# A change to a kernel

A Trainium2 kernel in Tile. Each change is traced through the code before it is run; then its result is given, and at the end why.

## The inputs

From the reference program:

~~~python
D_MODEL = 1024
BATCH = 1
SEQ = 512
DEPTH = 2
N_MIXERS = 2
N_ATTN_LAYERS = (DEPTH + 1) // 2
N_SSM_LAYERS = DEPTH // 2
HEAD_DIM = 64
ATTN_HEADS = D_MODEL // HEAD_DIM
ATTN_GROUPS = ((128, 1), (512, 4), (2048, 16))
N_ATTN_GROUPS = len(ATTN_GROUPS)
ATTN_WIDTH = ATTN_HEADS * HEAD_DIM
QKV_WIDTH = N_ATTN_GROUPS * 3 * ATTN_WIDTH
ALIBI_MAX_BIAS = 8.0
NEG_INF = -1e30
SSM_WIDTH = D_MODEL
SSM_GROUP_CH = 16
SSM_GROUPS = SSM_WIDTH // SSM_GROUP_CH
SSM_STATE = 64
SSM_DIRS = 2
SSM_DT_MIN = 1e-3
SSM_DT_MAX = 1e-1
FFN_HIDDEN = -(-8 * D_MODEL // (3 * 256)) * 256
NORM_EPS = 1e-6
kernel_name = "hybrid_dilated_attn_s5_encoder"
_drawn_inputs = setup_inputs
def setup_inputs(seed: int = 0) -> dict:
    key = jax.random.key(seed)
    ks = jax.random.split(key, 22)
    f32 = jnp.float32
    na, ns = N_ATTN_LAYERS, N_SSM_LAYERS
    g, p, c = SSM_GROUPS, SSM_STATE, SSM_GROUP_CH
    resid = (2 * DEPTH) ** -0.5
    def normal(k, shape, scale):
        return jax.random.normal(k, shape, f32) * scale
    def gain(k, shape):
        return 1.0 + 0.05 * jax.random.normal(k, shape, f32)
    return {
        "x": normal(ks[0], (BATCH, SEQ, D_MODEL), 1.0),
        "attn_norm": gain(ks[1], (na, D_MODEL)),
        "w_qkv": normal(ks[2], (na, D_MODEL, QKV_WIDTH), D_MODEL ** -0.5),
        "w_attn_out": normal(ks[3], (na, ATTN_WIDTH, D_MODEL), ATTN_WIDTH ** -0.5 * resid),
        "ssm_norm": gain(ks[4], (ns, D_MODEL)),
        "w_ssm_in": normal(ks[5], (ns, D_MODEL, SSM_WIDTH), D_MODEL ** -0.5),
        "a_re": -0.5 + 0.05 * jax.random.uniform(ks[6], (ns, SSM_DIRS, g, p), f32, -1.0, 1.0),
        "a_im": math.pi * jnp.arange(p, dtype=f32) + 0.05 * normal(ks[7], (ns, SSM_DIRS, g, p), 1.0),
        "log_dt": jax.random.uniform(ks[8], (ns, SSM_DIRS, g), f32,
                                     math.log(SSM_DT_MIN), math.log(SSM_DT_MAX)),
        "b_re": normal(ks[9], (ns, SSM_DIRS, g, p, c), (2 * c) ** -0.5),
        "b_im": normal(ks[10], (ns, SSM_DIRS, g, p, c), (2 * c) ** -0.5),
        "c_re": normal(ks[11], (ns, SSM_DIRS, g, c, p), p ** -0.5),
        "c_im": normal(ks[12], (ns, SSM_DIRS, g, c, p), p ** -0.5),
        "d_skip": normal(ks[13], (ns, SSM_WIDTH), 1.0),
        "w_glu": normal(ks[14], (ns, SSM_WIDTH, 2 * D_MODEL), SSM_WIDTH ** -0.5 * resid),
        "ffn_norm": gain(ks[15], (DEPTH, D_MODEL)),
        "w_ffn_in": normal(ks[16], (DEPTH, D_MODEL, 2 * FFN_HIDDEN), D_MODEL ** -0.5),
        "w_ffn_out": normal(ks[17], (DEPTH, FFN_HIDDEN, D_MODEL), FFN_HIDDEN ** -0.5 * resid),
        "final_norm": gain(ks[18], (D_MODEL,)),
    }
def setup_inputs(seed=0):
    import zlib
    import numpy as np
    out = dict(_drawn_inputs(seed))
    spreads = {}
    factors = {'attn_norm': 5.09,
     'ssm_norm': 32.164,
     'a_re': 200.0,
     'a_im': 2.877,
     'log_dt': 2.951,
     'b_re': 12.016,
     'b_im': 12.035,
     'c_re': 11.878,
     'c_im': 11.79,
     'ffn_norm': 4.906}
    for name, (base, spread) in spreads.items():
        noise = np.random.default_rng([zlib.crc32(name.encode()), seed]).standard_normal(out[name].shape)
        drawn = base * np.exp(spread * noise) if base else spread * noise
        out[name] = __import__('jax').numpy.asarray(drawn.astype(out[name].dtype))
    for name, factor in factors.items():
        out[name] = (out[name] * factor).astype(out[name].dtype)
    return out
~~~

## The kernel

This version passes the check below. Parts that the changes do not touch are left out, as marked.

~~~python
from contextlib import ExitStack
import numpy as np
import concourse.bass as bass
import concourse.tile as tile
from concourse import mybir
F32 = mybir.dt.float32
F32R = mybir.dt.float32r
ACTF = mybir.ActivationFunctionType
ALU = mybir.AluOpType
PSUM = bass.MemoryType.PSUM
P = 128
S = 512
D = 1024
KT = D // P
# ... lines 15 to 21 left out
def consts():
# ... lines 23 to 28 left out
        for T in range(2):
# ... lines 30 to 47 left out
    part = np.arange(128)
# ... lines 49 to 53 left out
def fv(ap):
    return ap.bitcast(F32)
class WStream:
# ... lines 57 to 60 left out
        self.lo_engine = k.nc.vector
# ... lines 62 to 80 left out
    def split_to(self, n):
        nc = self.k.nc
        while self.ns <= min(n, len(self.units) - 1):
            w = self.raw.pop(self.ns)
            a, b = w.shape[1], w.shape[2]
            hi = self.pool.tile([P, 1024], F32R, tag="whi", name="whi")
            lo = self.pool.tile([P, 1024], F32R, tag="wlo", name="wlo")
            hv, lv = (t[:, 0:a * b] for t in (hi, lo))
            wv = w.rearrange("p a b -> p (a b)")
            if self.ns in self.swap:
                src = w.rearrange("p a (g c) -> p a c g", c=16)
                h4, l4 = (t.rearrange("p (a c g) -> p a c g", a=a, c=16) for t in (hv, lv))
                nc.scalar.activation(out=h4, in_=src, func=ACTF.Copy)
                self.lo_engine.tensor_tensor(out=l4, in0=src, in1=fv(h4), op=ALU.subtract)
            else:
                nc.scalar.activation(out=hv, in_=wv, func=ACTF.Copy)
                self.lo_engine.tensor_tensor(out=lv, in0=wv, in1=fv(hv), op=ALU.subtract)
            self.hl[self.ns] = tuple(t.rearrange("p (a b) -> p a b", a=a) for t in (hv, lv))
            self.ns += 1
    def get(self, ahead=None):
        n = self.n
        self.n += 1
        self.load_to(n + self.la)
        self.split_to(n + (self.sa if ahead is None else ahead))
        return self.hl.pop(n)
# ... lines 106 to 130 left out
    def tile(self, shape, dt, tag, name):
        pool, tag = self.pools[self.n % len(self.pools)]
        self.n += 1
        return pool.tile(shape, dt, tag=tag, name=name)
# ... lines 135 to 140 left out
class Tables:
# ... lines 142 to 144 left out
        self.nc, self.a, self.ident, self.pool = k.nc, a, ident, pool
        self.rho, self.spare, self.ext = rho, [], None
# ... lines 147 to 153 left out
        self.z, self.C = {}, {}
# ... lines 155 to 160 left out
    def t(self, n, shape, bufs=1, tag=None):
# ... lines 162 to 170 left out
    def exp(self, x, out, em1=None):
        V = self.V
# ... lines 173 to 175 left out
        t, t2 = self.ext
        sc = [t[:, 128 * i:128 * i + n[0]] for i in range(4)]
        xc, nf, r, p = sc
        V.tensor_scalar(out=xc, in0=x, scalar1=-87.0, scalar2=88.0, op0=ALU.max, op1=ALU.min)
        V.tensor_scalar(out=nf, in0=xc, scalar1=self.LOG2E, scalar2=self.MAGIC, op0=ALU.mult, op1=ALU.add)
        V.tensor_scalar(out=nf, in0=nf, scalar1=self.MAGIC, scalar2=None, op0=ALU.subtract)
        V.scalar_tensor_tensor(out=r, in0=nf, scalar=-0.693359375, in1=xc, op0=ALU.mult, op1=ALU.add)
        V.scalar_tensor_tensor(out=r, in0=nf, scalar=2.12194440e-4, in1=r, op0=ALU.mult, op1=ALU.add)
        f = [1.0, 1.0 / 2, 1.0 / 6, 1.0 / 24, 1.0 / 120, 1.0 / 720, 1.0 / 5040]
        V.tensor_scalar(out=p, in0=r, scalar1=f[6], scalar2=None, op0=ALU.mult)
# ... lines 186 to 188 left out
        V.tensor_scalar(out=ii, in0=nf, scalar1=127.0, scalar2=8388608.0, op0=ALU.add, op1=ALU.mult)
# ... lines 190 to 193 left out
        V.scalar_tensor_tensor(out=out, in0=p, scalar=1.0, in1=p2, op0=ALU.add, op1=ALU.mult)
    def sincos(self, x, s, c, cm1):
        V = self.V
# ... lines 197 to 202 left out
        V.tensor_scalar(out=k_, in0=x, scalar1=1.0 / two_pi, scalar2=self.MAGIC, op0=ALU.mult, op1=ALU.add)
        V.tensor_scalar(out=k_, in0=k_, scalar1=self.MAGIC, scalar2=None, op0=ALU.subtract)
        V.scalar_tensor_tensor(out=r, in0=k_, scalar=-P1, in1=x, op0=ALU.mult, op1=ALU.add)
        V.scalar_tensor_tensor(out=r, in0=k_, scalar=-P2, in1=r, op0=ALU.mult, op1=ALU.add)
        V.scalar_tensor_tensor(out=r, in0=k_, scalar=-P3, in1=r, op0=ALU.mult, op1=ALU.add)
        V.tensor_scalar(out=r, in0=r, scalar1=0.25, scalar2=None, op0=ALU.mult)
        V.tensor_tensor(out=y2, in0=r, in1=r, op=ALU.mult)
        fs = [-1.0 / 6, 1.0 / 120, -1.0 / 5040, 1.0 / 362880]
        fc = [-1.0 / 2, 1.0 / 24, -1.0 / 720, 1.0 / 40320, -1.0 / 3628800]
        V.tensor_scalar(out=p, in0=y2, scalar1=fs[3], scalar2=None, op0=ALU.mult)
        for f in fs[2::-1]:
            V.scalar_tensor_tensor(out=p, in0=p, scalar=f, in1=y2, op0=ALU.add, op1=ALU.mult)
        V.scalar_tensor_tensor(out=s, in0=p, scalar=1.0, in1=r, op0=ALU.add, op1=ALU.mult)
        V.tensor_scalar(out=p, in0=y2, scalar1=fc[4], scalar2=None, op0=ALU.mult)
        for f in fc[3::-1]:
            V.scalar_tensor_tensor(out=p, in0=p, scalar=f, in1=y2, op0=ALU.add, op1=ALU.mult)
        V.tensor_scalar(out=c, in0=p, scalar1=1.0, scalar2=None, op0=ALU.add)
# ... lines 220 to 225 left out
    def loads(self):
        nc, a = self.nc, self.a
        self.ld = self.pool.tile([P, 512], F32, tag="tm2", name="ld")[0:64, 0:256].rearrange("p (i d s) -> p i d s", i=2, d=2)
# ... lines 229 to 241 left out
    def params(self):
        nc = self.nc
        ops = []
        V = self.V = Later(nc.vector, ops)
        ps = self.psb.tile([P, 2, 64], F32, tag="b", name="aps2")
# ... lines 247 to 249 left out
        are, aim, dt = (ps_[:, 64 * i:64 * i + 64] for i in range(3))
# ... lines 251 to 254 left out
        V.tensor_tensor(out=zz[:, 0:64], in0=are, in1=dt, op=ALU.mult)
        V.tensor_scalar(out=zz[:, 64:128], in0=zz[:, 0:64], scalar1=8.0, scalar2=None, op0=ALU.mult)
# ... lines 257 to 260 left out
        V.tensor_tensor(out=th[:, 0:64], in0=aim, in1=dt, op=ALU.mult)
# ... lines 262 to 276 left out
        V.tensor_tensor(out=pw[0][:, 0, :], in0=ez[:, 0:64], in1=cs[:, 0:64], op=ALU.mult)
        V.tensor_tensor(out=pw[1][:, 0, :], in0=ez[:, 0:64], in1=sn[:, 0:64], op=ALU.mult)
        t1 = self.scratch("pt1", 512)
        t1, t2, iv, lm1 = t1[:, 0:256], t1[:, 256:320], t1[:, 320:384], t1[:, 384:448]
        V.tensor_tensor(out=lm1, in0=em[:, 0:64], in1=cs[:, 0:64], op=ALU.mult)
        V.tensor_tensor(out=lm1, in0=lm1, in1=cm[:, 0:64], op=ALU.add)
        V.tensor_tensor(out=iv, in0=are, in1=are, op=ALU.mult)
        V.tensor_tensor(out=t2, in0=aim, in1=aim, op=ALU.mult)
        V.tensor_tensor(out=iv, in0=iv, in1=t2, op=ALU.add)
        V.reciprocal(out=iv, in_=iv)
# ... lines 287 to 315 left out
        self.Z = self.t("Z", [2, 4, 15, 16])
# ... lines 317 to 333 left out
        ps = self.psb.tile([P, 2, 128], F32, tag="b", name="cps")
        for i in range(2):
            nc.tensor.transpose(ps[:, i, :], ct[:, i].rearrange("p d s -> p (d s)"), self.ident)
        self.C[T] = self.t("C", [2, 8, 16], 2)
        nc.scalar.activation(out=self.C[T].rearrange("p i g c -> p i (g c)"), in_=ps, func=ACTF.Copy)
    def elem_ph(self, T, i):
# ... lines 340 to 343 left out
        lo = [self.AB[:, j, :, 0, 8 * T:8 * T + 8].rearrange("p k (g o) -> p g o k", o=1).to_broadcast(sh) for j in range(2)]
        hi = [self.AB[:, j, :, 1, 8 * T:8 * T + 8].rearrange("p k (g o) -> p g k o", o=1).to_broadcast(sh) for j in range(2)]
# ... lines 346 to 356 left out
        nc, V = self.nc, self.nc.vector
# ... lines 358 to 372 left out
    def elem_out(self, T, s):
        tt = self.nc.gpsimd.tensor_tensor
        g0 = 8 * T + 4 * s
        C = self.C[T][:, :, 4 * s:4 * s + 4]
# ... lines 377 to 382 left out
    def elem_z(self, T, s, i):
        nc = self.nc
        B, C = self.B[T, s], self.C[T][:, :, 4 * s:4 * s + 4]
# ... lines 386 to 392 left out
        ps = self.psb.tile([P, 2, 2, 128], F32, tag="b", name="tps")
# ... lines 394 to 399 left out
        ps = self.psb.tile([P, 240], F32, tag="b", name="eps")
# ... lines 401 to 422 left out
    def pieces(self):
# ... lines 424 to 433 left out
        for T in range(KT):
# ... lines 435 to 452 left out
def build(tc, a, out):
# ... lines 454 to 462 left out
    def qk_units(p, lo=0, hi=7):
# ... lines 464 to 484 left out
    for half in range(2):
# ... lines 486 to 494 left out
        for part in range(2):
# ... lines 496 to 505 left out
    LATE = range(4, KT)
# ... lines 507 to 516 left out
    with ExitStack() as ctx:
        left = ctx.enter_context(tc.tile_pool(name="const", bufs=1, side="left"))
        wpool = ctx.enter_context(tc.tile_pool(name="w", bufs=3, side="left"))
        right = ctx.enter_context(tc.tile_pool(name="hT", bufs=1, side="right"))
        ctx.enter_context(tc.manual_schedule())
        ws = WStream(k, units, swap, wpool, 3, 2)
# ... lines 523 to 527 left out
        ident = cst[:, 1032:1160]
# ... lines 529 to 536 left out
        def norm_tile(pool, i, m, src_psum=None):
            src = hT[m] if src_psum is None else src_psum
            hi = pool.tile([P, S], F32R, tag=f"hi{m}", name=f"xhi{m}")
            lo = pool.tile([P, S], F32R, tag=f"lo{m}", name=f"xlo{m}")
# ... lines 541 to 563 left out
        Xp = xs.enter_context(tc.tile_pool(name="X", bufs=1, side="right"))
# ... lines 565 to 568 left out
        at, atp = ExitStack(), ExitStack()
        ap_ = at.enter_context(tc.tile_pool(name="attn", bufs=1, side="left"))
        pss = atp.enter_context(tc.tile_pool(name="pss", bufs=2, space=PSUM))
        pst = atp.enter_context(tc.tile_pool(name="pst", bufs=2, space=PSUM))
# ... lines 573 to 591 left out
        for g, r0 in ((a["ssm_norm"], 0), (a["ffn_norm"], 8)):
# ... lines 593 to 596 left out
        def gain_cols(i):
            n, c0 = (8, 24)[i], (0, 8)[i]
            gp = pst.tile([P, S], F32, tag="pt", name="gtp")[:, 0:n]
# ... lines 600 to 659 left out
        def gemm_a(X, dst, wl=None, ks=range(KT), start=True, stop=True, hook=None):
            hi, lo = wl if wl is not None else ws.get()
            ks = list(ks)
            for kt in ks:
                if hook and kt == hook[0]:
                    hook[1]()
                for j, (w, x) in enumerate(((hi, X[kt][0]), (hi, X[kt][1]), (lo, X[kt][0]))):
                    nc.tensor.matmul(dst, w[:, kt, :], x, start=(start and kt == ks[0] and j == 0),
                                     stop=(stop and kt == ks[-1] and j == 2))
                bg.tick(3 * MM)
# ... lines 670 to 681 left out
                ps = pool.tile([P, S], F32, tag=tag, name="gps")
# ... lines 683 to 745 left out
        def emit_v(blk):
            for g in (1, 2):
                V = ap_.tile([P, 4, 4, 2, 64], F32R, tag=f"VB{g}", name=f"VB{g}")
                ps = [psg.tile([P, 2, 256], F32, tag="g", name="vps") for _ in range(2)]
                wl = [ws.get(), ws.get(ahead=1)]
                for rp in range(2):
                    for half in range(2):
                        hi, lo = wl[half]
# ... lines 754 to 763 left out
                        if rp == 1 and half == 0 and (g == 1 or blk == 0):
                            ws.split_to(ws.n + 1)
                    for r in (2 * rp, 2 * rp + 1):
                        pv = ps[rp][:, r % 2, :].rearrange("p (h e) -> p h e", e=64)
                        nc.scalar.activation(out=V[:, r, :, 0, :], in_=pv, func=ACTF.Copy, scale=rsc[:, r:r + 1])
                        nc.vector.scalar_tensor_tensor(out=V[:, r, :, 1, :], in0=pv, scalar=rsc[:, r:r + 1],
                                                       in1=fv(V[:, r, :, 0, :]), op0=ALU.mult, op1=ALU.subtract)
                if g == 2 and blk:
                    ws.split_to(ws.n + 1)
# ... lines 773 to 784 left out
        def sc1(h, bp):
            c = head(h)
            p, e = h // 2, h % 2
            QA, QB, QL = qk[p]["Q"]
# ... lines 789 to 804 left out
        def sc2(p, rp):
            cc = [head(2 * p + e) for e in range(2)]
            q = qk[p]
            pp = [pss.tile([P, 2, 256], F32, tag="s", name="sps") for e in range(2)]
            for j in range(2):
                r = 2 * rp + j
                cs = slice(r * 128, (r + 1) * 128)
                for i, (nq, nk) in enumerate((("q2", "k2"), ("q3", "k3"))):
                    for e in range(2):
                        rows = slice(64 * e, 64 * e + 64)
                        nc.tensor.matmul(pp[e][:, j, 128 * i:128 * i + 128], q[nq][rows, cs], q[nk][rows, cs],
                                         start=True, stop=True)
            for e, c in enumerate(cc):
                for j in range(2):
                    r = 2 * rp + j
                    nc.vector.tensor_tensor_reduce(out=c.P2[:, r, :], in0=pp[e][:, j, :], in1=dist23,
# ... lines 821 to 830 left out
        def weigh(h, part):
# ... lines 832 to 834 left out
            if part == 0:
# ... lines 836 to 840 left out
            elif part == 1:
                for k_ in range(2):
                    o = slice(4 * k_, 4 * k_ + 4)
                    nc.vector.tensor_tensor(out=w[:, o], in0=st[:, 16 + 4 * (1 - k_):20 + 4 * (1 - k_)], in1=st[:, o], op=ALU.subtract)
                nc.vector.tensor_scalar(out=w, in0=w, scalar1=80.0, scalar2=None, op0=ALU.min)
                nc.scalar.activation(out=w, in_=w, func=ACTF.Exp)
            elif part == 2:
# ... lines 848 to 854 left out
            else:
                for j in range(4):
                    nc.scalar.activation(out=c.P1[:, j, :], in_=c.P1[:, j, :], func=ACTF.Copy, scale=w[:, j:j + 1])
        def tr(h, t):
            c = head(h)
            ps = pst.tile([P, S], F32, tag="pt", name="ptp")
            if t < 2:
                pv = ps.rearrange("p (t r b i) -> p t r b i", t=2, r=4, b=2)
                for u in range(2):
                    m = 2 * t + u
                    bs = ((m, 1), (m + 1, 0)) if m < 3 else ((0, 0), (3, 1))
                    for x, (b, half) in enumerate(bs):
                        nc.tensor.transpose(pv[:, u, :, x, :], c.P1[:, b, half * 128:half * 128 + 128], ident)
            else:
                for u in range(2):
                    r = 2 * (t - 2) + u
                    for g in range(2):
                        nc.tensor.transpose(ps[:, u * 256 + g * 128:u * 256 + g * 128 + 128],
                                            c.P2[:, r, g * 128:g * 128 + 128], ident)
            PT = ap_.tile([P, 2, S], F32R, tag="PT", name="PT", bufs=3)
            nc.scalar.activation(out=PT[:, 0, :], in_=ps, func=ACTF.Copy)
            nc.vector.tensor_tensor(out=PT[:, 1, :], in0=ps, in1=fv(PT[:, 0, :]), op=ALU.subtract)
            c.PT[t] = PT
        def pv(h, t):
# ... lines 879 to 883 left out
            PT = c.PT.pop(t)
# ... lines 885 to 901 left out
            if t == 1:
                t1 = t1x[64 * e:64 * e + 64]
                nc.scalar.activation(out=t1, in_=c.o[64:128, :, 0:256], func=ACTF.Copy)
                nc.vector.tensor_tensor(out=t1, in0=c.o[0:64, :, 256:512], in1=t1, op=ALU.add)
                nc.vector.tensor_tensor(out=oT[p][64 * e:64 * e + 64, :].rearrange("p (b c) -> p b c", b=2),
                                        in0=c.o[0:64, :, 0:256], in1=t1, op=ALU.add)
# ... lines 908 to 912 left out
        def W(h):
            return [(c, lambda i=i: weigh(h, i)) for i, c in enumerate((1500, 1000, 1500, 1200))]
# ... lines 915 to 917 left out
        def mix(x, y):
            n = min(len(x), len(y))
            return [p for q in zip(x, y) for p in q] + x[n:] + y[n:]
        def scores(h):
            w, x = W(h), A(h + 1)
            v = W(h + 1)
            return A(h) + [w[0], x[0], w[1], x[1], w[2], v[0], w[3], v[1]]
        def values(h):
            return mix(B(h), W(h + 1)[2:]) + B(h + 1)
        spans = [[], [], scores(0) + values(0), scores(2) + values(2), scores(4), values(4), scores(6) + values(6),
                 scores(8), values(8), scores(10) + values(10), scores(12), values(12) + A(14)[0::2],
                 A(14)[1::2] + W(14)[:1] + A(15)]
        for st, pieces in zip(plan, spans):
            if st[0] == "qk":
                bg.span(pieces, 24 * MM * (st[3] - st[2]))
                emit_qk(*st[1:])
            else:
                bg.span(pieces, 96 * MM)
# ... lines 936 to 938 left out
        def sq_add(m, acc):
            sq = Yp.tile([P, S], F32, tag="sq", name="sq", bufs=1)
            if m == 0:
                nc.gpsimd.tensor_tensor(out=acc, in0=hT[m], in1=hT[m], op=ALU.mult)
            else:
                nc.gpsimd.tensor_tensor(out=sq, in0=hT[m], in1=hT[m], op=ALU.mult)
                nc.gpsimd.tensor_tensor(out=acc, in0=acc, in1=sq, op=ALU.add)
        def rs_begin(acc, pool, tag):
            ps = pool.tile([P, S], F32, tag=tag, name="msps")
            for r in range(4):
                nc.tensor.matmul(ps[:, r:r + 1], acc[:, r * 128:(r + 1) * 128], ones, start=True, stop=True)
            r_ = left.tile([P, 4], F32, tag="rcol", name="rcol", bufs=2)
            rs_col(ps[:, 0:4], r_)
            return r_
        def rs_end(r_, pool, tag):
            rB = left.tile([P, S], F32, tag="rsB", name="rsB2", bufs=1)
            rs_bcast(pool, tag, r_, rB)
            return rB
        XO = {}
        def xo(m, eng):
            hi = Xp.tile([P, S], F32R, tag=f"hi{m}", name=f"ohi{m}")
            lo = Xp.tile([P, S], F32R, tag=f"lo{m}", name=f"olo{m}")
            nc.scalar.activation(out=hi, in_=oT[m], func=ACTF.Copy)
            eng.tensor_tensor(out=lo, in0=oT[m], in1=fv(hi), op=ALU.subtract)
            XO[m] = (hi, lo)
        w, v = W(14), W(15)
        tailp = [w[1], v[0], w[2], v[1], w[3]] + values(14)
        for m in range(KT - 1):
            xo(m, nc.gpsimd if m else nc.vector)
            if m < 5:
                tailp.pop(0)[1]()
        first = []
        bg.span(tailp, 4 * (KT - 1) * 3 * MM - 3500)
        for m in range(4):
            wl = ws.get(ahead=min(1, 3 - m))
            ps = (psg, psg, pss, pss)[m].tile([P, S], F32, tag="ggss"[m], name="aps")
            if m == 0:
                for i, parts in enumerate((((0, 0), (1, 0)), ((0, 1),))):
                    for kt in range(KT - 1):
                        if (i, kt) == (0, 2):
                            after()
                        for w, x in parts:
                            nc.tensor.matmul(ps, wl[w][:, kt, :], XO[kt][x], start=(i, kt, w) == (0, 0, 0), stop=False)
                        bg.tick((2 - i) * MM)
            else:
                gemm_a(XO, ps, wl=wl, ks=range(KT - 1), stop=False)
            if m + 3 < 4:
                wk = ap_.tile([P, S], F32R, tag="q2", name="wk", bufs=2)[:, 0:256].rearrange("p (l c) -> p l c", l=2)
                for l in range(2):
                    nc.gpsimd.tensor_copy(wk[:, l, :], fv(wl[l][:, KT - 1, :]))
                wl = [wk[:, l:l + 1, :] for l in range(2)]
            first.append((wl, ps))
        bg.span([], 1)
        xo(KT - 1, nc.vector)
        for wl, ps in first:
            for j, (w, x) in enumerate(((0, 0), (0, 1), (1, 0))):
                nc.tensor.matmul(ps, wl[w][:, wl[w].shape[1] - 1, :], XO[KT - 1][x], start=False, stop=(j == 2))
        at.close()
        Yp = ctx.enter_context(tc.tile_pool(name="Y", bufs=1, side="left"))
        f0 = ExitStack()
        acc = Yp.tile([P, S], F32, tag="acc", name="acc", bufs=1)
        tbx = ExitStack()
        tb = tbx.enter_context(tc.tile_pool(name="tab", bufs=1, side="left"))
        dram = ctx.enter_context(tc.tile_pool(name="dram", bufs=1, space=bass.MemoryType.DRAM))
        tabs = Tables(k, a, cst, ident, tb, dram, left.tile([P, 64], F32, name="rho"))
        tabs.loads()
        total = (KT - 5) * 24 * MM - 48 * MM + 2 * (HALF * 2 * 24 + KT * HALF * 3) * MM * 0.925
        Y = []
        for m in range(KT):
            if m == 4:
                atp.close()
                psf = Cycle(((psg, "g"),) * 2 + ((f0.enter_context(tc.tile_pool(name="psf", bufs=2, space=PSUM)), "f"),) * 2)
                psb = f0.enter_context(tc.tile_pool(name="psb", bufs=2, space=PSUM))
                tabs.ptm = f0.enter_context(tc.tile_pool(name="ptm", bufs=1, space=PSUM))
                tabs.pbb = f0.enter_context(tc.tile_pool(name="pbb", bufs=1, space=PSUM))
                tabs.psb = psb
                bg.span(tabs.pieces(), total)
            if m < 4:
                ps = first[m][1]
                ws.split_to(ws.n + min(m, 1))
            else:
                ps = psf.tile([P, S], F32, tag="f", name="aps")
                bg.hold = m == KT - 1
                gemm_a(XO, ps)
                bg.hold = False
            nc.vector.tensor_tensor(out=hT[m], in0=ps, in1=hT[m], op=ALU.add)
            Y.append(norm_tile(Yp, 1, m))
            sq_add(m, acc)
        os_.close()
        xs.close()
        def ffn_in(hp, ep, psp, X, st, lo_, hi_, off, hid, pool_mult):
            def evac(j, gp, up):
                rB = st["rB"]
                g = ep.tile([P, S], F32, tag="g", name="g", bufs=2)
                u = ep.tile([P, S], F32, tag="u", name="u", bufs=2)
                nc.vector.tensor_tensor(out=g, in0=gp, in1=rB, op=ALU.mult)
                nc.scalar.activation(out=g, in_=g, func=ACTF.Silu)
                nc.vector.tensor_tensor(out=u, in0=up, in1=rB, op=ALU.mult)
                eng = nc.gpsimd if pool_mult else nc.vector
                eng.tensor_tensor(out=u, in0=u, in1=g, op=ALU.mult)
                hi = hp.tile([P, S], F32R, tag=f"hh{j - off}", name="hh")
                lo = hp.tile([P, S], F32R, tag=f"hl{j - off}", name="hl")
                nc.scalar.activation(out=hi, in_=u, func=ACTF.Copy)
                nc.vector.tensor_tensor(out=lo, in0=u, in1=fv(hi), op=ALU.subtract)
                hid[j] = (hi, lo)
            late = []
            for j in range(lo_, hi_):
                gp = psp.tile([P, S], F32, tag="f", name="gps2")
                if st["rB"] is None and not late:
                    up = psp.tile([P, S], F32, tag="f", name="ups")
                    both = [(ws.get(ahead=1), gp), (ws.get(ahead=1), up)]
                    bg.hold = True
                    for wl, o in both:
                        gemm_a(X, o, wl=wl, ks=range(KT - 1), stop=False)
                    r_ = rs_begin(*st["acc"])
                    for wl, o in both:
                        gemm_a(X, o, wl=wl, ks=[KT - 1], start=False)
                    bg.hold = False
                    late.append((j, gp, up))
                    continue
                def finish():
                    st["rB"] = rs_end(r_, *st["acc"][1:])
                    evac(*late.pop())
                gemm_a(X, gp, hook=(2, finish) if late else None)
                up = psp.tile([P, S], F32, tag="f", name="ups")
                gemm_a(X, up)
                evac(j, gp, up)
        def silu_state(acc, pool, tag):
            return {"rB": None, "acc": (acc, pool, tag)}
        hp0 = f0.enter_context(tc.tile_pool(name="hid0", bufs=1, side="right"))
        e0 = f0.enter_context(tc.tile_pool(name="e0", bufs=1, side="right"))
        st = silu_state(acc, psb, "b")
        hid = {}
        Z = []
        acc2 = Yp.tile([P, S], F32, tag="acc", name="acc2", bufs=1)
        ld = {}
        tbx2 = []
        def load_tab(T, *names):
            for n in names:
                shape, src = {"Ti": ([8, 2, 128], tabs.TinD[T]), "ph": ([2, S], tabs.PhD[T]), "Bt": ([2, 8, 128], tabs.BD[T]),
                              "Mt": ([8, 128], tabs.MD[T].rearrange("l c g x -> (l c) g x"))}[n]
                t = tbx2[0].tile([P] + shape, F32, tag=n, name=n, bufs=2)
                nc.sync.dma_start(out=t, in_=src)
                ld.setdefault(T, {})[n] = t
        stx = ExitStack()
        for half in range(2):
            ffn_in(hp0, e0, psf, Y, st, half * HALF, (half + 1) * HALF, half * HALF, hid, False)
            for m in range(KT):
                ps = psf.tile([P, S], F32, tag="f", name="fps")
                hs_ = [hid[half * HALF + i] for i in range(HALF)]
                gemm_a(hs_[:8], ps, stop=False)
                gemm_a(hs_[8:], ps, ks=range(HALF - 8), start=False)
                if half == 0:
                    nc.vector.tensor_tensor(out=hT[m], in0=ps, in1=hT[m], op=ALU.add)
                else:
                    t = e0.tile([P, S], F32, tag="g", name="hn", bufs=2)
                    nc.vector.tensor_tensor(out=t, in0=ps, in1=hT[m], op=ALU.add)
                    nc.scalar.activation(out=hT[m].rearrange("p (h r j) -> p r h j", h=2, r=4),
                                         in_=t.rearrange("p (r j h) -> p r h j", h=2, r=4), func=ACTF.Copy)
                    Z.append(norm_tile(Yp, 2, m))
                    sq_add(m, acc2)
                if half == 1 and m == 3:
                    bg.span([], 1)
                    tbx.close()
                    tbx2.append(stx.enter_context(tc.tile_pool(name="stab", bufs=1, side="left")))
                if half == 1 and m >= 3 and m < 7:
                    load_tab((m - 3) // 2, *(("Mt", "Bt"), ("Ti", "ph"))[m % 2])
        f0.close()
# ... lines 1107 to 1114 stand in the diff
        for t in Us:
            nc.vector.memset(t[:, :, 0:1], 0.0)
            nc.vector.memset(t[:, :, 65:66], 0.0)
        rr = [sp.tile([P, 8, 64], F32, name=f"rr{i}") for i in range(2)]
        for t in rr:
            nc.vector.memset(t[:, :, 0:1], 0.0)
        xs_ = {}
        vt = {}
        def s_v(T, g):
            Ti = ld[T]["Ti"]
            U = Us[T % 3]
            if g == 0:
                vt[T] = pV.tile([P, 2, 8, 64], F32, tag="V", name="V")
            V = vt[T]
            us_ = (U[:, g, 0:64], bass.AP(tensor=U.tensor, offset=U.offset + 66 * g + 65, ap=[list(U.ap[0]), [-1, 64]]))
            for ri in range(2):
                for d in range(2):
                    nc.tensor.matmul(V[64 * d:64 * d + 64, ri, g, :], Ti[:, g, ri, 64 * d:64 * d + 64], us_[d],
                                     start=(g == 0), stop=(g == 7))
# ... lines 1134 to 1161 stand in the diff
                xx[T].append(x)
        xx = {}
        def s_R(T):
            R = []
            for i, x in enumerate(xx.pop(T)):
                r = sp.tile([P, 8, 64], F32, tag=f"x{i}", name=f"x{i}", bufs=1)
                nc.scalar.activation(out=r[0:64], in_=x[0:64].rearrange("p (g j) -> p g j", g=8), func=ACTF.Copy)
                b = x[64:128]
                nc.scalar.activation(out=r[64:128], func=ACTF.Copy,
                                     in_=bass.AP(tensor=b.tensor, offset=b.offset + 63, ap=[list(b.ap[0]), [64, 8], [-1, 64]]))
                R.append(r)
            xs_[T] = R
        yps = {}
        ysb = {}
        yT = {}
        def s_out(T, q):
            Bt, Mt = ld[T]["Bt"], ld[T]["Mt"]
            U = Us[T % 3]
            if q == 0:
                yps[T] = pY.tile([P, 4, 8, 16], F32, tag="y", name="yps")
            y = yps[T]
            R = xs_[T]
            for i in range(3):
                for gp in range(2):
                    g = q + 4 * gp
                    o = y[64 * gp:64 * gp + 64, q].rearrange("p l c -> p (l c)")
                    if i == 0:
                        nc.tensor.matmul(o, U[:, g, 1:65], Mt[:, g, :], start=True, stop=False)
                    else:
                        nc.tensor.matmul(o, R[i - 1][:, g, :], Bt[:, i - 1, g, :], start=False, stop=(i == 2))
        def s_gelu(T):
            if T % 2 == 0:
# ... lines 1194 to 1223 stand in the diff
            nc.vector.tensor_tensor(out=us[T], in0=ps, in1=rB, op=ALU.mult)
        def s_move(T, lo_=0, hi_=8):
# ... lines 1226 to 1278 stand in the diff
            for part in range(2):
                ps = p1.tile([P, S], F32, tag="f", name="pe")
                gemm_a(yT, ps, wl=tuple(w[:, :, part * 128:part * 128 + 128] for w in (hi, lo)), ks=range(4))
# ... lines 1282 to 1333 stand in the diff
            nc.vector.tensor_tensor(out=hT[m], in0=hT[m], in1=sg, op=ALU.add)
            X3.append(norm_tile(Yp, 3, m))
            sq_add(m, acc3)
        s0.close()
        stx.close()
        f1 = ExitStack()
        e1 = f1.enter_context(tc.tile_pool(name="e1", bufs=1, side="left"))
        hp1 = f1.enter_context(tc.tile_pool(name="hid1", bufs=1, side="left"))
        pA = [(f1.enter_context(tc.tile_pool(name=f"psA{i}", bufs=2, space=PSUM)), "f") for i in range(2)]
        pA = Cycle((pA[0], pA[0], pA[1], pA[1]))
        pB = f1.enter_context(tc.tile_pool(name="psB", bufs=1, space=PSUM))
        fn = a["final_norm"]
        hrow = [e1.tile([P, D], F32, name=f"hr{q}") for q in range(4)]
        def h_tr(q, half):
            ps = pB.tile([P, S], F32, tag=f"t{q}", name="hps")
            for i in range(4):
                m = half * 4 + i
                nc.tensor.transpose(ps[:, i * 128:(i + 1) * 128], hT[m][:, q * 128:(q + 1) * 128], ident)
            nc.scalar.activation(out=hrow[q][:, half * 512:half * 512 + 512], in_=ps, func=ACTF.Copy)
        st = silu_state(acc3, pB, "t0")
        hid = {}
        bg.span([(440, lambda q=q, h_=h_: h_tr(q, h_)) for q in range(4) for h_ in range(2)], HT * 48 * MM * 0.8)
        ffn_in(hp1, e1, pA, X3, st, 0, HT, 0, hid, True)
        bg.span([], 1)
        gfin = [Yp.tile([P, S], F32, tag=tg, name="gfin", bufs=1) for tg in ("acc", "sq")]
        for i in range(2):
            nc.scalar.dma_start(out=gfin[i], in_=bass.AP(tensor=fn.tensor, offset=fn.offset + i * S, ap=[[0, P], [1, S]]))
        ssum = cols[:, 32:40].rearrange("p (q h) -> p q h", q=4)
        ov = out.rearrange("(j l) d -> l j d", l=8)
        def fin_half(q, fh, ps):
            hv = hrow[q][:, fh * 512:fh * 512 + 512]
            nc.vector.tensor_tensor(out=hv, in0=ps, in1=hv, op=ALU.add)
            sq = e1.tile([P, S], F32, tag="g", name="fsq", bufs=2)
            nc.scalar.activation(out=sq, in_=hv, func=ACTF.Square, accum_out=ssum[:, q, fh:fh + 1])
            if fh == 0:
                nc.gpsimd.tensor_tensor(out=hv, in0=hv, in1=gfin[0], op=ALU.mult)
        def fin_tok(q):
# ... lines 1371 to 1380 left out
            nc.scalar.activation(out=h0, in_=h0, func=ACTF.Copy, scale=r_)
# ... lines 1382 to 1385 left out
        for fh in range(2):
            pool_, tg = ((pA, ["f"] * 4), (pB, ["t0", "t1", "t2", "t3"]))[fh]
            ps = [pool_.tile([P, S], F32, tag=tg[q], name="ops2") for q in range(4)]
            def mms(q, w, kp):
                for kk in range(2):
                    kt = 2 * kp + kk
                    xh, xl = (x[:, q * 128:(q + 1) * 128] for x in hid[kt])
                    for j, (x, ww) in enumerate(((xh, w[0]), (xh, w[1]), (xl, w[0]))):
# ... lines 1394 to 1396 left out
            for kp in range(NK - last):
                w = ws.get()
                for q in range(4):
                    mms(q, w, kp)
            if last:
                wl = [ws.get() for _ in range(last)]
                for q in range(4):
                    for i in range(last):
                        mms(q, wl[i], NK - last + i)
# ... lines 1406 to 1429 left out
~~~

## The check

Each version is built for the chip and then run in the instruction-level simulator with its race detector on. The run must end, and the outputs must be finite and agree with the reference within bounds. A version can fail by a data race, a semaphore race, a deadlock, NaN or inf, wrong values, a read of memory that it has not written, or a refusal by the build. The simulator fills memory that was never written with NaN and refuses most reads of bytes that still belong to an earlier tile. Tile gives a tile its slot at its first write; tiles of one tag take their slots in the order in which the code first writes them, while other ready work may be reordered; a deadlock over slots is found when the kernel is built.

## Change 1, to the kernel above

~~~diff
--- before.py
+++ after.py
@@ -1107,8 +1107,8 @@
         gs.close()
         s0 = ExitStack()
         sp = s0.enter_context(tc.tile_pool(name="ssm", bufs=1, side="right"))
-        pV = s0.enter_context(tc.tile_pool(name="psV", bufs=1, space=PSUM))
-        pY = s0.enter_context(tc.tile_pool(name="psY", bufs=2, space=PSUM))
+        pV = s0.enter_context(tc.tile_pool(name="psV", bufs=2, space=PSUM))
+        pY = s0.enter_context(tc.tile_pool(name="psY", bufs=1, space=PSUM))
         pT = s0.enter_context(tc.tile_pool(name="psT", bufs=1, space=PSUM))
         p1 = s0.enter_context(tc.tile_pool(name="ps1", bufs=2, space=PSUM))
         Us = [sp.tile([P, 576], F32, name=f"U{i}")[:, 0:528].rearrange("p (g j) -> p g j", g=8) for i in range(3)]
@@ -1134,28 +1134,29 @@
         def s_rho(T):
             v = tabs.rho[:, 8 * T:8 * T + 8].rearrange("p (g o) -> p g o", o=1)
             nc.scalar.activation(out=rr[T % 2][:, :, 1:64], in_=v.to_broadcast([P, 8, 63]), func=ACTF.Copy)
-        def s_scan(T):
+        def s_pre(T):
             ph = ld[T]["ph"]
             C, Sn = ph[:, 0, :], ph[:, 1, :]
             rho = rr[T % 2].rearrange("p g j -> p (g j)")
-            V = vt.pop(T)
-            Vr, Vi = (V[:, i].rearrange("p g j -> p (g j)") for i in range(2))
-            tl = lambda n, b=1: sp.tile([P, S], F32, tag=n, name=n, bufs=b)
+            Vr, Vi = (vt[T][:, i].rearrange("p g j -> p (g j)") for i in range(2))
             W = []
             for A_, B_, op in ((Vr, Vi, ALU.add), (Vi, Vr, ALU.subtract)):
-                t1, t2 = tl("t1", 2), tl("t2", 2)
+                t1, t2 = (sp.tile([P, S], F32, tag=n, name=n, bufs=2) for n in ("t1", "t2"))
                 nc.vector.tensor_tensor(out=t1, in0=A_, in1=C, op=ALU.mult)
                 nc.vector.tensor_tensor(out=t2, in0=B_, in1=Sn, op=ALU.mult)
                 nc.gpsimd.tensor_tensor(out=t1, in0=t1, in1=t2, op=op)
                 W.append(t1)
-            Q = []
-            for i in range(2):
-                q = W[i]
-                nc.vector.tensor_tensor_scan(out=q, data0=rho, data1=W[i], initial=0.0, op0=ALU.mult, op1=ALU.add)
-                Q.append(q)
+            for q, w in zip((Vr, Vi), W):
+                nc.vector.tensor_tensor_scan(out=q, data0=rho, data1=w, initial=0.0, op0=ALU.mult, op1=ALU.add)
+        def s_post(T):
+            ph = ld[T]["ph"]
+            C, Sn = ph[:, 0, :], ph[:, 1, :]
+            Q = [vt[T][:, i].rearrange("p g j -> p (g j)") for i in range(2)]
+            vt.pop(T)
             xx[T] = []
             for i, (A_, B_, op) in enumerate(((Q[0], Q[1], ALU.subtract), (Q[1], Q[0], ALU.add))):
-                x, t2 = Yp.tile([P, S], F32, tag=("sq", "acc")[i], name="xx", bufs=1), tl("t2", 2)
+                x = Yp.tile([P, S], F32, tag=("sq", "acc")[i], name="xx", bufs=1)
+                t2 = sp.tile([P, S], F32, tag="t2", name="t2", bufs=2)
                 nc.vector.tensor_tensor(out=x, in0=A_, in1=C, op=ALU.mult)
                 nc.vector.tensor_tensor(out=t2, in0=B_, in1=Sn, op=ALU.mult)
                 nc.gpsimd.tensor_tensor(out=x, in0=x, in1=t2, op=op)
@@ -1194,30 +1195,37 @@
                 ysb[T // 2] = sp.tile([P, 8, 2, 4, 16], F32, tag="ys", name="ys", bufs=1)
             nc.scalar.activation(out=ysb[T // 2][:, :, T % 2], in_=yps.pop(T).rearrange("p q l c -> p l q c"),
                                  func=ACTF.Gelu_apprx_tanh)
-        def s_tr(t2):
-            yt = pT.tile([P, 8, 2, 64], F32, tag="yt", name="yt")
-            for l in range(8):
-                nc.tensor.transpose(yt[:, l].rearrange("p g j -> p (g j)"),
-                                    ysb[t2][:, l].rearrange("p t q c -> p (t q c)"), ident)
-            for gp in range(2):
-                hi = sp.tile([P, 8, 64], F32R, name=f"yh{t2}{gp}")
-                lo = sp.tile([P, 8, 64], F32R, name=f"yl{t2}{gp}")
-                nc.scalar.activation(out=hi, in_=yt[:, :, gp, :], func=ACTF.Copy)
-                nc.vector.tensor_tensor(out=lo, in0=yt[:, :, gp, :], in1=fv(hi), op=ALU.subtract)
-                yT[2 * t2 + gp] = tuple(x.rearrange("p l j -> p (l j)") for x in (hi, lo))
-        def V_pieces(T):
+        def s_tr(t2, half):
+            yt = pT.tile([P, 4, 128], F32, tag="yt", name="yt")
+            y = ysb[t2].rearrange("p l t q c -> p l (t q c)")[:, 4 * half:4 * half + 4]
+            for l in range(4):
+                nc.tensor.transpose(yt[:, l], y[:, l], ident)
+            nc.scalar.activation(out=y, in_=yt, func=ACTF.Copy)
+            if half == 1:
+                y = ysb[t2].rearrange("p l t q c -> p l (t q c)")
+                for gp in range(2):
+                    hi = sp.tile([P, 8, 64], F32R, name=f"yh{t2}{gp}")
+                    lo = sp.tile([P, 8, 64], F32R, name=f"yl{t2}{gp}")
+                    nc.scalar.activation(out=hi, in_=y[:, :, 64 * gp:64 * gp + 64], func=ACTF.Copy)
+                    nc.vector.tensor_tensor(out=lo, in0=y[:, :, 64 * gp:64 * gp + 64], in1=fv(hi), op=ALU.subtract)
+                    yT[2 * t2 + gp] = tuple(x.rearrange("p l j -> p (l j)") for x in (hi, lo))
+        def s_V(T):
             s_rho(T)
-            p = [(350, lambda g=g: s_v(T, g)) for g in range(8)]
-            c, f = p[-1]
-            return p[:-1] + [(c, lambda: (f(), s_scan(T)))]
-        def O_pieces(T):
-            p = [(846, lambda q=q: s_out(T, q)) for q in range(4)]
-            c, f = p[-1]
-            r = p[:-1] + [(c, lambda: (f(), s_gelu(T)))]
-            return r
-        def run(pieces):
-            for c, f in pieces:
-                f()
+            for g in range(8):
+                s_v(T, g)
+            if T + 2 < KT:
+                load_tab(T + 2, "Ti")
+            s_pre(T)
+        def s_O(T):
+            for q in range(4):
+                s_out(T, q)
+            s_gelu(T)
+            if T + 3 < KT:
+                s_move(T + 3)
+            if T + 2 < KT:
+                load_tab(T + 2, "Mt", "Bt")
+        def s_ph(T):
+            load_tab(T + 2, "ph")
         us = {}
         def s_u(T, ps, rB):
             us[T] = sp.tile([P, S], F32, tag="u", name="u", bufs=2)
@@ -1226,53 +1234,15 @@
             for l in range(lo_, hi_):
                 nc.sync.dma_start(out=Us[T % 3][112 - 16 * l:128 - 16 * l, :, 1:65], in_=us[T][:, 64 * l:64 * l + 64])
         ws.lo_engine = nc.gpsimd
-        late = []
-        for T in range(KT):
-            if T == 2:
-                ps = pT.tile([P, 8, 2, 64], F32, tag="yt", name="sps2")[:, 0:4].rearrange("p a b c -> p (a b c)")
-            else:
-                ps = p1.tile([P, S], F32, tag="f", name="sps2")
-            if T == 0:
-                ps0, r0 = ps, []
-                gemm_a(Z, ps)
-                continue
-            if T == 1:
-                ps1 = ps
-                gemm_a(Z, ps, hook=(2, lambda: r0.append(rs_begin(acc2, pY, "y"))))
-                continue
-            if T == 2:
-                def first():
-                    r0.append(rs_end(r0.pop(), pY, "y"))
-                    for i, p_ in enumerate((ps0, ps1)):
-                        s_u(i, p_, r0[0])
-                        s_move(i)
-                gemm_a(Z, ps, hook=(1, first))
-                rB = r0[0]
-            else:
-                gemm_a(Z, ps)
-            run(late)
-            if T > 2:
-                s_R(T - 3)
-            late = []
-            s_u(T, ps, rB)
-            if T == 2:
-                s_move(T)
-            run(V_pieces(T - 2))
-            load_tab(T, "Ti")
-            if T > 2:
-                load_tab(T - 1, "ph")
-                run(O_pieces(T - 3))
-                s_move(T)
-                load_tab(T - 1, "Mt", "Bt")
-                if T % 2 == 0:
-                    late.append((0, lambda T=T: s_tr((T - 3) // 2)))
-        ws.lo_engine = nc.vector
-        early = []
-        def glu_early(pool, tag, ks=range(6), hook=None, **kw):
-            wl = ws.get(**kw)
-            ps = pool.tile([P, S], F32, tag=tag, name="pe")
-            gemm_a(yT, ps, wl=wl, ks=ks, stop=False, hook=hook)
-            early.append((wl, ps))
+        gps, rB = {}, []
+        def s_g(T, part=None, hook=None):
+            if part != 1:
+                gps[T] = (ws.get(), (pT if T == 2 else p1).tile([P, S], F32, tag="yt" if T == 2 else "f", name="sps2"))
+            wl, ps = gps[T]
+            ks = {None: range(KT), 0: range(KT // 2), 1: range(KT // 2, KT)}[part]
+            gemm_a(Z, ps, wl=wl, ks=ks, start=part != 1, stop=part != 0, hook=hook)
+        def s_su(T):
+            s_u(T, gps.pop(T)[1], rB[0])
         parts = {}
         def glu_part(m):
             hi, lo = ws.get()
@@ -1282,52 +1252,47 @@
                 t = Yp.tile([P, S], F32, tag=("hi", "lo")[part] + str(m), name="gpart")
                 nc.scalar.activation(out=t, in_=ps, func=ACTF.Copy)
                 parts[m, part] = t
-        ws.lo_engine = nc.gpsimd
-        s_R(KT - 3)
-        run(V_pieces(KT - 2))
-        load_tab(KT - 1, "ph")
-        glu_part(LATE[0])
-        run(O_pieces(KT - 3))
-        load_tab(KT - 1, "Mt", "Bt")
-        glu_part(LATE[1])
-        s_R(KT - 2)
-        run(V_pieces(KT - 1))
-        glu_part(LATE[2])
-        s_tr(2)
-        run(O_pieces(KT - 2))
+                yield
+        r0 = []
+        def first():
+            rB.append(rs_end(r0.pop(), pY, "y"))
+            for i in range(2):
+                s_su(i)
+                s_move(i)
+        def run(*fs):
+            for f in fs:
+                f[0](*f[1:])
+        fill = [glu_part(m) for m in LATE]
+        s_g(0)
+        s_g(1, hook=(2, lambda: r0.append(rs_begin(acc2, pY, "y"))))
+        s_g(2, hook=(1, first))
+        run((s_su, 2), (s_move, 2), (s_g, 3, 0), (s_V, 0), (s_g, 3, 1), (s_su, 3), (s_post, 0), (s_V, 1), (s_g, 4),
+            (s_ph, 0), (s_R, 0), (s_O, 0), (s_su, 4), (s_post, 1), (s_V, 2),
+            (s_g, 5, 0), (s_ph, 1), (s_g, 5, 1), (s_R, 1), (s_O, 1), (s_su, 5), (s_post, 2), (s_V, 3),
+            (s_tr, 0, 0), (s_ph, 2), (s_g, 6, 0), (s_tr, 0, 1), (s_R, 2), (s_post, 3), (s_g, 6, 1), (s_su, 6), (s_V, 4),
+            (s_O, 2), (s_ph, 3), (s_R, 3), (s_post, 4), (s_g, 7, 0), (s_O, 3), (s_g, 7, 1), (s_su, 7), (s_V, 5),
+            (s_tr, 1, 0), (s_ph, 4), (s_R, 4), (s_O, 4), (s_tr, 1, 1), (s_post, 5), (s_V, 6),
+            (next, fill[0]), (s_ph, 5), (next, fill[0]), (s_R, 5), (s_O, 5), (s_post, 6), (s_V, 7), (s_tr, 2, 0),
+            (next, fill[1]), (s_tr, 2, 1), (s_R, 6), (s_post, 7), (next, fill[1]), (s_O, 6), (next, fill[2]), (next, fill[2]))
         ws.lo_engine = nc.vector
-        glu_part(LATE[3])
-        s_R(KT - 1)
-        run(O_pieces(KT - 1))
-        glu_early(p1, "f", ahead=1)
-        s_tr(KT // 2 - 1)
-        glu_early(p1, "f", ahead=1)
+        run((s_R, 7), (s_O, 7), (next, fill[3]), (s_tr, 3, 0), (next, fill[3]), (s_tr, 3, 1))
         Yl = [yT[q] for q in range(KT)]
         acc3 = Yp.tile([P, S], F32, tag="acc", name="acc3", bufs=1)
         X3 = []
-        def glu_mm(pool, tag):
-            if early:
-                wl, ps = early.pop(0)
-                gemm_a(Yl, ps, wl=wl, ks=range(6, KT), start=False)
-                if early:
-                    ws.split_to(ws.n + 1)
+        for m in range(KT):
+            pp = pV.tile([P, 2, 8, 64], F32, tag="V", name="pg").rearrange("p i g j -> p i (g j)")
+            pp = [pp[:, i] for i in range(2)]
+            if m in LATE:
+                wl = ws.get()
+                for part in range(2):
+                    gemm_a(Yl[4:], pp[part], wl=tuple(w[:, :, part * 128:part * 128 + 128] for w in wl), ks=range(4))
+                    t = parts.pop((m, part))
+                    nc.vector.tensor_tensor(out=t, in0=pp[part], in1=t, op=ALU.add)
+                    pp[part] = t
             else:
-                ps = pool.tile([P, S], F32, tag=tag, name="pg")
-                gemm_a(Yl, ps)
-            return ps
-        for m in range(KT):
-            if m in LATE:
-                wl, pp = ws.get(), []
                 for part in range(2):
-                    ps = (pY, p1)[part].tile([P, S], F32, tag="yf"[part], name="pg")
-                    gemm_a(Yl[4:], ps, wl=tuple(w[:, :, part * 128:part * 128 + 128] for w in wl), ks=range(4))
-                    t = parts.pop((m, part))
-                    nc.vector.tensor_tensor(out=t, in0=ps, in1=t, op=ALU.add)
-                    pp.append(t)
-                pa, pg = pp
-            else:
-                pa = glu_mm(pY, "y")
-                pg = glu_mm(p1, "f")
+                    gemm_a(Yl, pp[part])
+            pa, pg = pp
             sg = sp.tile([P, S], F32, tag="u", name="sg", bufs=2)
             nc.scalar.activation(out=sg, in_=pg, func=ACTF.Sigmoid)
             nc.vector.tensor_tensor(out=sg, in0=pa, in1=sg, op=ALU.mult)
~~~

### Trace

1. Hunks in order.
 - Pools: `psV` bufs 1 to 2, `psY` 2 to 1; `psT` and `ps1` keep their bufs.
 - `s_scan` splits into `s_pre` (scan output into `vt[T]` in PSUM) and `s_post` (reads it, writes `xx[T]` in Yp tags `sq` and `acc`).
 - `s_tr` becomes two halves through a [P, 4, 128] `yt`, copied back over `ysb[t2]`.
 - `V_pieces`/`O_pieces` become `s_V`, `s_O`, `s_ph`, which also issue the table loads and `s_move`.
 - The T loop becomes `s_g`, `s_su` with the dict `gps` and the list `rB`.
 - `glu_part` becomes a generator, and flat `run(...)` lists set the order from `(s_su, 2)` on.
 - The final GLU loop takes tag `V` tiles; `glu_early` and `glu_mm` go.

2. PSUM banks. `V` is 2*8*64*4 = 4096 bytes, two banks, times 2 bufs = 4. `y` is 4*8*16*4 = 2048 bytes, 1 bank. `yt` is 4*128*4 = 2048 bytes, 1 bank; the `s_g(2)` use of tag `yt` is [P, 512] fp32, the same size. `f` is 2 banks. 4+1+1+2 = 8, which fits the 8 banks that the Trainium skill's PSUM page gives.

3. Operands of `s_pre` and `s_post`. The scan reads `rho` and `w` from SBUF and writes fp32 into PSUM on VectorE; fp32 writes there are allowed. `out=x, in0=A_, in1=C` has one PSUM input. GpSimd touches only `t1`, `t2`, `x`, all in SBUF. Vr is overwritten only after both products read it: W[0] and W[1] are both formed before the `zip((Vr, Vi), W)` loop. Legal.

4. `V` slots, 2. The list gives V0, post0, V1, post1, V2, post2, V3, post3, V4, post4, V5, post5, V6, post6, V7, post7. V2 takes V0's slot and post0 stands earlier; the last, V7, takes V5's slot after post5. `pg` at m=0 takes V6's slot after post6. Closed.

5. `us` slots, tag `u` with 2. u3 takes u1's slot; `s_move(1)` is in `first()`. u5 takes u3's; `s_move(3)` is in `s_O(0)`, before `(s_su, 5)`. u6 needs `s_move(4)` in `s_O(1)`; u7 needs `s_move(5)` in `s_O(2)`. Each move finds its source: `s_O(2)` moves 5 after `su5`, `s_O(4)` moves 7 after `su7`. Closed.

6. `Us[T % 3]`. `s_move(T + 3)` overwrites what `s_out(T)` read, and follows those reads inside `s_O(T)`. V3 comes after O0, V5 after O2, V7 after O4, so each reads its own T. Closed.

7. Tables, 2 slots each. `Ti(T+2)` loads after the eight `s_v(T)`. `ph(T+2)` loads in `s_ph(T)`, which follows post(T) each time and precedes V(T+2): ph0 before V2, ph3 before V5, ph5 before V7. `Mt`, `Bt` load after `s_out(T)`. The first two T come from the m = 3..6 loads. Closed.

8. `xx` and `R`, one buffer per tag. post(T) must follow R(T-1): R2 then post3, R4 then post5, R6 then post7, all present. R(T) must follow O(T-1): O2 stands before R3, O3 before R4, O6 before R7. Closed.

9. Weights and `f` tiles. `get` splits n+2 with three slots, so the consumers of n-1 must already be coded. Split parts, such as `(s_g, 5, 0)` and `(s_g, 5, 1)`, both end before the next get; each `fill[i]` gets two `next` calls before `fill[i+1]` starts. Unit order stays Z 0..7, LATE 4..7, then m = 0. ps5 takes ps3's slot after su3, ps7 takes ps5's after su5, the first `pe` takes ps6's after su6. Closed.

10. `s_tr` contents. Four transposes read `y[:, l]`, then ScalarE overwrites those four l from `yt`. In half 1 all eight l hold transposed data, and `64 * gp` selects the same columns as the old `yt[:, :, gp, :]`. yT[0..3] exist after `(s_tr, 1, 1)`, before `fill[0]` reads them. Values agree.

11. `ys` slot. `s_gelu` makes `ysb[T // 2] = sp.tile(..., tag="ys", name="ys", bufs=1)` when T is even. So the first write of ysb[1] (in O2) needs every access to ysb[0] done, and that of ysb[2] (in O4) every access to ysb[1]. Does the split of `s_tr` keep that?
 - ysb[0]: O0, O1, `(s_tr, 0, 0)`, `(s_tr, 0, 1)`, then O2. Holds.
 - ysb[1]: O2, O3, `(s_tr, 1, 0)`, `(s_ph, 4)`, `(s_R, 4)`, `(s_O, 4)`, `(s_tr, 1, 1)`. O4 comes before half 1.
 - ysb[2]: O4, O5, `(s_tr, 2, 0)`, `(s_tr, 2, 1)`, then O6. Holds.
 - ysb[3]: O6, O7, then both halves. Nothing follows it.

12. The middle trip followed. `s_O(4)` calls `s_gelu(4)`, a ScalarE Gelu whose output is the new ysb[2]. Its only slot still belongs to ysb[1]. The remaining accesses to ysb[1] are in `s_tr(1, 1)`: four transposes of `y[:, l]` for l = 4..7, `nc.scalar.activation(out=y, in_=yt, ...)`, two ScalarE copies to `hi` and two VectorE subtracts. The ScalarE ones are coded behind the Gelu on the same engine. Issued in code order, the Gelu waits for a release that needs ScalarE work behind it: a cycle. In the code before, `s_tr(1)` was in `late` and ran before `O_pieces(4)`, so one slot was enough.

13. Could reordering break the cycle? The transposes of half 1 depend on ysb[1] and on `yt`, not on the Gelu, so a scheduler free to pass a blocked instruction could issue them first. However, the section runs under `tc.manual_schedule()`, whose name points to code order; its rule is not among the printed lines. The kernel also takes care about exactly this: `wl = [ws.get(), ws.get(ahead=1)]` holds back the split of a third unit while consumers of the first are not yet coded, which fits engines that keep code order. ScalarE's queue is strict FIFO by the Trainium skill's PSUM page, so the chip cannot pass the Gelu either.

14. Remaining places. `yps` with one slot: each `s_gelu(T)` reads it before `s_out(T + 1)` writes. `rs_begin` and `rs_end` share the single `y` slot in sequence; `rs_col` reads the first before the broadcast. In the last loop `pp[part] = t` replaces the view after the add reads it, and the `pg` that takes its slot waits for its readers. `gpart` tags reuse Z tiles after `(s_g, 7, 1)`. These close.

15. Weighing. Banks, tables, values and the other tags hold. The one fault is the single `ys` slot: the first write of ysb[2] in `s_O(4)` stands ahead of the last reads of ysb[1] in `s_tr(1, 1)`, with ScalarE on both ends. It is met on every schedule that keeps code order, and a wait over a slot is found when the kernel is built. A pass remains only if blocked work may be overtaken. The forecast is a deadlock.

Verdict before the run: it deadlocks (chance of passing: 13 in 100).

### Result

The version deadlocked.

~~~text
DeadlockException: Deadlock detected!
Tile ys_10415 (needed by I-10416, InstActivation from kernel.py::1196) is waiting for a slot of tag 'ys' (without tag= or offset=, a tile's tag is its name) of pool 'ssm' (bufs=1); all of that tag's slots are held by ys_10218.
Tile ph_10527 (needed by I-10528, InstDMACopy from kernel.py::1081) is waiting for a slot of tag 'ph' (without tag= or offset=, a tile's tag is its name) of pool 'stab' (bufs=2); all of that tag's slots are held by ph_10232, ph_10382.
If the tiles on a line above must be live at the same time, raise bufs= for their tag or give some of them another tag.
  line 1391, in kernel: with tile.TileContext(nc) as tc:
~~~

## Trying a fix

Steps 11 and 12 found this: ys_10415 is ysb[2], first written by the Gelu of (s_O, 4), and ys_10218 is ysb[1], still owed to (s_tr, 1, 1). The ph_10527 line is likely its consequence, since (s_post, 5) stands behind both. Half 1 must precede (s_O, 4).

~~~diff
--- before.py
+++ after.py
@@ -1272,5 +1272,5 @@
             (s_tr, 0, 0), (s_ph, 2), (s_g, 6, 0), (s_tr, 0, 1), (s_R, 2), (s_post, 3), (s_g, 6, 1), (s_su, 6), (s_V, 4),
             (s_O, 2), (s_ph, 3), (s_R, 3), (s_post, 4), (s_g, 7, 0), (s_O, 3), (s_g, 7, 1), (s_su, 7), (s_V, 5),
-            (s_tr, 1, 0), (s_ph, 4), (s_R, 4), (s_O, 4), (s_tr, 1, 1), (s_post, 5), (s_V, 6),
+            (s_tr, 1, 0), (s_ph, 4), (s_R, 4), (s_tr, 1, 1), (s_O, 4), (s_post, 5), (s_V, 6),
             (next, fill[0]), (s_ph, 5), (next, fill[0]), (s_R, 5), (s_O, 5), (s_post, 6), (s_V, 7), (s_tr, 2, 0),
             (next, fill[1]), (s_tr, 2, 1), (s_R, 6), (s_post, 7), (next, fill[1]), (s_O, 6), (next, fill[2]), (next, fill[2]))
~~~

All reads of ysb[1] now stand before the Gelu that starts ysb[2], as they do for the other pairs. The swap allocates nothing: the yt tile has its slot back after the ScalarE copy of half 0, and R4, the tables and move 7 keep their places. The ph wait should clear with it. What weighs against a pass is a second fault, in values or in a left-out line, that the deadlock hid. Chance of passing: 85 in 100.

The patched version passed the check.

The run confirms that the one swap frees the `ys` slot and that the `ph` wait was downstream. The forecast held, and no second fault showed in the simulator; the patched version was not run on a chip. The patch cures the fault and keeps both halves of `s_tr`. It gives up having `(s_O, 4)` between the halves of pair 1. The other pairs already had this order, so no other place needs mending.

## Why change 1 failed

A tag has only as many slots as its `bufs`, as the code and the message show. So with one `ys` slot, and ScalarE kept to code order, all ScalarE uses of one pair's tile must be coded before the next pair's first Gelu. Before the change, `late` held `s_tr(1)` whole and `run(late)` came ahead of `O_pieces(4)`, which protected the slot.

On a chip. The build stops while the instructions are being ordered, so no program exists and nothing reaches a chip.

The trace in hindsight. The forecast was right. Steps 11 and 12 decided it. The result settles step 13's doubt: blocked work did not get past. That step leaned on the name of `tc.manual_schedule()`, whose rule is not printed, and its remark on chip queues does not bear on a build-time cycle. Step 9's unit order and step 14's `rs_col` rest partly on left-out lines. Step 15's "The one fault" is borne out, since the patched version passed with that one order changed. One count needs correcting: step 13 says that `ws.get(ahead=1)` holds back the split of a third unit. By step 9's count the first `get` has already split units n to n+2, so the unit held back is the fourth, n+3, which would take the first unit's slot. The point of that step stands.

To carry over. When the uses of a tile are split into parts and the parts are interleaved in a hand-written order, check for each tile of the tag that the last part stands before the first write of the tile that takes its slot; with `bufs=1` that is the next tile of the tag.
